# A change to a kernel

A Trainium2 kernel in raw Bass. Each change is traced through the code before it is run; then its result is given, and at the end why.

## The inputs

From the reference program:

~~~python
D_MODEL = 1024
BATCH = 1
SEQ = 256
DEPTH = 1
CHUNK = 64
CONV_DIM = D_MODEL
CONV_WIDTH = 31
GLA_HEADS = 4
GLA_DK = D_MODEL // 2
GLA_DV = D_MODEL
GLA_HK = GLA_DK // GLA_HEADS
GLA_HV = GLA_DV // GLA_HEADS
GATE_RANK = 16
GATE_TAU = 16.0
N_GROUPS = 8
EXPERTS_PER_GROUP = 8
N_EXPERTS = N_GROUPS * EXPERTS_PER_GROUP
TOP_K = 2
D_EXPERT = D_MODEL // 2
MOE_BLOCK = 128
LN_EPS = 1e-5
RMS_EPS = 1e-6
DEEPNORM_ALPHA = (2.0 * DEPTH) ** 0.25
DEEPNORM_BETA = (8.0 * DEPTH) ** -0.25
IN_SPLITS = (CONV_DIM, CONV_DIM, GLA_DK, GLA_DK, GLA_DV, GLA_DV, GATE_RANK, D_MODEL, D_MODEL)
D_IN_PROJ = sum(IN_SPLITS)
N_BRANCH = 4
BRANCH_W = D_MODEL // N_BRANCH
NEG_BIG = -1e30
LOG_FLOOR = 1e-30
HG_HEADS = 4
HG_DK = 128
HG_DV = BRANCH_W // HG_HEADS
POOL_WINDOWS = (2, 4, 8, 16)
POOL_GROUP = BRANCH_W // len(POOL_WINDOWS)
SA_HEADS = 4
SA_DH = BRANCH_W // SA_HEADS
IDX_HEADS = 8
IDX_DH = 64
TOPK_MAX = 256
Q_BLOCK = 128
N_MEM = 256
MEM_HEADS = 4
N_IN = sum(SPLIT_SIZES)
def setup_inputs(seed=0):
    out = dict(first_inputs(seed))
    for name, value in second_inputs(seed + 1).items():
        if name != "x":
            out[name + "_2"] = value
    return out
def setup_inputs(seed=0):
    import zlib
    import numpy as np
    out = dict(_drawn_inputs(seed))
    spreads = {}
    factors = {'b_in': 2.784,
     'conv_b': 3.034,
     'conv_ln_b': 4.501,
     'b_conv_out': 3.788,
     'b_gate_up': 2.757,
     'gla_norm_g': 2.8,
     'b_router_group': 5.668,
     'b_router_expert': 5.751,
     'norm_mem_2': 4.41}
    for name, (base, spread) in spreads.items():
        noise = np.random.default_rng([zlib.crc32(name.encode()), seed]).standard_normal(out[name].shape)
        drawn = base * np.exp(spread * noise) if base else spread * noise
        out[name] = __import__('jax').numpy.asarray(drawn.astype(out[name].dtype))
    for name, factor in factors.items():
        out[name] = (out[name] * factor).astype(out[name].dtype)
    return out
~~~

## The kernel

This version passes the check below. Parts that the changes do not touch are left out, as marked.

~~~python
from contextlib import ExitStack
import numpy as np
import concourse.bass as bass
from concourse import mybir
F32 = mybir.dt.float32
F32R = mybir.dt.float32r
I32 = mybir.dt.int32
ALU = mybir.AluOpType
ACT = mybir.ActivationFunctionType
AX = mybir.AxisListType.X
P = 128
T = 256
TT = T // P
D = 1024
DT = D // P
CHUNK = 64
NC = T // CHUNK
# ... lines 18 to 21 left out
NG, EPG, NE = 8, 8, 64
DE = 512
ET = DE // P
SLOTS = 32
QUAD = 4
NQ = NE // QUAD
ROUNDS = T // SLOTS
HH, HDV = 4, 64
# ... lines 30 to 34 left out
SLOT_COLS = 4096
# ... lines 36 to 66 left out
CON, NCON = columns(CONST_SIZES)
# ... lines 68 to 72 left out
    put = lambda n, v: c.__setitem__((slice(None), slice(CON[n][0], sum(CON[n]))), v)
# ... lines 74 to 103 left out
        self.uses, self.place, self.turn = [0] * 8, {}, 0
# ... lines 105 to 121 left out
class Ring:
    def __init__(self, sem, name, slabs, places):
        self.slabs, self.places, self.last_group = slabs, dict(zip(slabs, places)), {}
        self.landed = {s: sem(f"{name}_landed{s}") for s in sorted(set(places))}
        self.count, self.before, last = {}, {}, {}
# ... lines 127 to 131 left out
    def wait_landed(self, pe, slab):
        pe.wait_ge(self.landed[self.slot(slab)], self.count[slab])
        return self.slot(slab)
    def slot(self, slab):
        return self.places[slab]
    def load(self, sp, banks, slab, dst, src):
        self.wait_free(sp, banks, slab)
        sp.dma_start(dst, src).then_inc(self.landed[self.slot(slab)], 16)
    def wait_free(self, sp, banks, slab):
        if self.before[slab]:
            banks.wait_full(sp, self.last_group[self.before[slab]])
class Line:
    def __init__(self, eng):
        self.eng, self.count = eng, {}
    def done(self, ins, sem):
        ins.then_inc(sem, 1)
        self.count[sem.name] = self.count.get(sem.name, 0) + 1
        self.eng.wait_ge(sem, self.count[sem.name])
    def read(self, ins, banks, group):
        ins.then_inc(banks.free_of(group), 1)
# ... lines 152 to 157 left out
IN_SLABS = ["g0", "a1", "g1", "k", "v0", "v1", "q", "r0", "r1", "ga0", "ga1", "gb0", "gb1"]
# ... lines 159 to 164 left out
class Chip:
    def __init__(self, nc, ctx, d):
# ... lines 167 to 172 left out
        with nc.sbuf_tensor("ring", [P, RING2 * SLOT_COLS], F32) as self.ring:
# ... lines 174 to 185 left out
        self.psum = ctx.enter_context(nc.psum_tensor("psum", [P, 8, 512], F32))
        self.banks1 = self.banks2 = Banks(self.sem, "bank")
# ... lines 188 to 196 left out
    def A(self, slot, cols=2048, at=0):
        if slot >= 4:
            a = (slot - 4) * 2048 + at
            return self.shared[:, a:a + cols]
        return self.arena[:, slot * 2048 + at:slot * 2048 + at + cols]
    def parts(self, slot, cols=2048, at=0):
# ... lines 203 to 209 left out
    def tiles(self, slot, n, w=T, at=0):
# ... lines 211 to 226 left out
    def gain(self, name):
        place = dict(b_out=(self.arena, 2 * 2048 + D), ln1_g=(self.arena, 3 * 2048), ln1_b=(self.arena, 3 * 2048 + D),
                     ln2_g=(self.rowbuf, 0), ln2_b=(self.rowbuf, D), n_mix_post=(self.arena, 3 * 2048),
# ... lines 230 to 232 left out
    def load_gain(self, sp, name):
        sp.dma_start(self.gain(name), self.d["gains"][GAINS.index(name)]).then_inc(self.sem("gains_in"), 16)
    def wait_gain(self, eng, name):
        eng.wait_ge(self.sem("gains_in"), 16 * (GAINS.index(name) + 1))
# ... lines 237 to 248 left out
    def slab(self, slot, k=DT):
        return self.ring_cols(slot * SLOT_COLS, SLOT_COLS).rearrange("p (k n) -> p k n", k=k)
def pe_group(K, pe, banks, group, weights, acts, out=(slice(0, P), slice(0, T)), bias=None):
# ... lines 252 to 265 left out
def pe_slab_tiles(K, pe, banks, ring, slab, groups, acts, first=0, last=True):
    w = K.slab(ring.wait_landed(pe, slab))
# ... lines 268 to 271 left out
        ring.last_group[slab] = groups[-1]
# ... lines 273 to 279 left out
    for half in range(2):
# ... lines 281 to 296 left out
def dve_centre(K, line, banks, group, x, sem):
    b = banks.wait_full(line.eng, group)
    for m in range(DT):
        ins = line.eng.tensor_tensor(x[:, m, :], x[:, m, :], K.psum[:, b, 0:T], ALU.subtract)
        if m < DT - 1:
            line.done(ins, K.sem(sem))
        else:
            line.read(ins, banks, group)
            line.eng.sem_inc(K.sem(sem), 1)
# ... lines 306 to 320 left out
class InSplit:
# ... lines 322 to 325 left out
        self.K = K
# ... lines 327 to 330 left out
    def part(self, n, low):
# ... lines 332 to 334 left out
        slab, i = self.SLABS[n // 4], n % 4
        w = self.K.slab(self.K.ring1.wait_landed(eng, slab))
        return w[:, 2 * i:2 * i + 2, :] if slab in self.ROWS else w[:, :, i * P:(i + 1) * P]
    def wait_read(self, eng, n):
        slab, i = self.SLABS[n // 4], n % 4
        if slab not in self.ROWS:
# ... lines 341 to 344 left out
        else:
            eng.wait_ge(self.K.sem("rows_read"), 3 * self.ROWS.index(slab) + i + 1)
    def high(self, L, n):
        src = self.source(L.eng, n)
        if n >= self.BUFS:
            self.wait_read(L.eng, n - self.BUFS)
        L.done(L.eng.activation(self.part(n, 0), src, ACT.Copy), self.K.sem("in_high"))
    def low(self, L, n):
        src = self.source(L.eng, n)
# ... lines 354 to 358 left out
def block1_pe(K, pe):
    B, R, S = K.banks1, K.ring1, K.sem
# ... lines 361 to 369 left out
    for m in range(4):
        pe.wait_ge(S(f"first_in{m}"), 16)
        b = B.take(pe, f"a{m}")
        for j in range(DT):
            if m == 0 and j % 4 == 0:
                pe.wait_ge(S(f"x_in{j // 4}"), 16)
            ins = pe.matmul(K.psum[:, b, 0:T], w[:, m, j, :], x[:, j, :], start=(j == 0), stop=(j == DT - 1))
        ins.then_inc(B.full[b], 1)
    R.last_group["a0"] = "a3"
    split = InSplit(K)
    def slab_tiles(slab, name, a, some=range(4)):
        for m in some:
# ... lines 382 to 384 left out
            for j in range(DT):
                ins = three_passes(pe, K.psum[:, b, 0:T], [split.part(n, i)[:, j, :] for i in range(2)],
                                   [p[:, j, :] for p in split.x], j == 0, j == DT - 1)
            ins.then_inc(B.full[b], 1)
    pe.wait_ge(S("x_low"), DT)
    for slab, name, a in (("g0", "g", 0), ("a1", "a", 4), ("g1", "g", 4)):
# ... lines 391 to 395 left out
    def rows(slab, name, bias):
# ... lines 397 to 400 left out
        for i in range(4):
# ... lines 402 to 404 left out
            for t in range(TT):
                for j in range(2):
                    xt = [p[:, 2 * i + j, t * P:(t + 1) * P] for p in split.x]
                    ins = three_passes(pe, K.psum[:, banks[t], :], xt, [p[:, j, :] for p in w], False, i == 3 and j == 1)
                if i == 3:
                    ins.then_inc(B.full[banks[t]], 1)
            if i < 3:
                ins.then_inc(S("rows_read"), 1)
# ... lines 413 to 433 left out
        for pair in range(2):
# ... lines 435 to 464 left out
    for pair in range(2):
# ... lines 466 to 473 left out
    pe.drain().then_inc(S("moe_read0"), FREED)
# ... lines 475 to 492 left out
    pe.drain().then_inc(S("moe_read1"), FREED)
    m8 = K.tiles(8, DT)
    for t in range(TT):
        for s in range(2):
            w = K.slab(R.wait_landed(pe, f"wo{s}"))
            b = B.take(pe, f"wo{t}_{s}")
            for j in range(DT):
                if s == t == 0:
                    pe.wait_ge(S("merged1"), j + 1)
                ins = pe.matmul(K.psum[:, b, :], m8[:, j, t * P:(t + 1) * P], w[:, j, :], start=(j == 0),
                                stop=(j == DT - 1))
            ins.then_inc(B.full[b], 1)
            if t == TT - 1:
                R.last_group[f"wo{s}"] = f"wo1_{s}"
    for i in (2, 3):
        pe.drain().then_inc(S(f"moe_read{i}"), FREED)
    V = moe_views(K)
# ... lines 510 to 523 left out
def block1_act(K, act):
    B, S, L = K.banks1, K.sem, K.line("act", act)
    ps = K.psum
    sg = K.tiles(4, DT)
    def evac(group, out, func, bias=0.0, scale=1.0, rows=slice(0, P), cols=slice(0, T)):
        b = B.wait_full(act, group)
        L.read(act.activation(out, ps[rows, b, cols], func, bias=bias, scale=scale), B, group)
# ... lines 531 to 545 left out
        L.done(act.activation(flat, flat, ACT.Ln, bias=1.0), S("soft"))
    def outputs(slab, i):
        if slab in ("g0", "g1"):
# ... lines 549 to 564 left out
        elif slab in ("v0", "v1"):
# ... lines 566 to 571 left out
        elif slab in ("r0", "r1"):
            m = i + 4 * int(slab[1])
            evac(f"r{m}", K.tiles(7, DT)[:, m, :], ACT.Silu, bias=K.v("b_r", m))
        elif slab in ("ga0", "ga1"):
# ... lines 576 to 588 left out
        slab, i = InSplit.SLABS[done // 4], done % 4
# ... lines 590 to 592 left out
        elif slab in ("r0", "r1") and i % 2:
# ... lines 594 to 611 left out
    for m in range(DT):
        L.done(act.activation(K.tiles(4, DT)[:, m, :], K.tiles(3, DT)[:, m, :], ACT.Silu,
                              bias=K.v("cln_b", m), scale=K.v("cln_g", m)), S("conv_act"))
# ... lines 615 to 621 left out
        for half in range(2 - t):
# ... lines 623 to 631 left out
def block1_dve(K, dve):
    B, S, L = K.banks1, K.sem, K.line("dve", dve)
    ps = K.psum
# ... lines 635 to 645 left out
    taps, tap, after, turn = S("taps"), [0] * DT, [0] * DT, [0]
    def some_taps(tiles, n):
        for _ in range(n):
# ... lines 649 to 653 left out
            if w == 0:
                ins = dve.tensor_scalar(conv[:, m, :], u[:, m, 0:T], cw[:, m, 0:1], K.v("conv_b", m), ALU.mult, ALU.add)
            else:
                dve.wait_ge(taps, after[m])
                ins = dve.scalar_tensor_tensor(conv[:, m, :], u[:, m, w:w + T], cw[:, m, w:w + 1], conv[:, m, :],
                                               ALU.mult, ALU.add)
            ins.then_inc(taps, 1)
# ... lines 661 to 679 left out
    def next_state(c):
        if c == 0:
            B.wait_read(dve, "chunk_sum")
        for h in range(GH):
# ... lines 684 to 686 left out
            if c == 0:
                ins = dve.tensor_copy(state[:, h, :], kv)
            else:
                B.wait_full(dve, f"o{c - 1}")
                ins = dve.scalar_tensor_tensor(state[:, h, :], state[:, h, :], dec[:, h, c:c + 1], kv,
# ... lines 692 to 696 left out
        dve.sem_inc(S("state"), 1)
# ... lines 698 to 736 left out
    for pair in range(2):
        norm_heads(pair)
    dve.sem_inc(S("gla_conv"), 1)
    some_taps(range(DT), CW * DT)
    dve.wait_ge(taps, CW * DT)
    dve.sem_inc(S("gla_conv"), 1)
# ... lines 743 to 757 left out
    dve.sem_inc(S("gla_conv"), 1)
# ... lines 759 to 765 left out
    mem, mem_rstd = K.tiles(10, DT), K.A(5, T, 1756)
# ... lines 767 to 801 left out
def block1_sp(K, sp):
    S, R, d = K.sem, K.ring1, K.d
    by_tile = lambda w: w.rearrange("(k p) n -> p k n", p=P)
    first, x = K.first_slab(R), K.tiles(0, DT)
    def load_first(m):
        sp.dma_start(first[:, m].rearrange("p k n -> p (k n)"), d["w_in_first"][m]).then_inc(S(f"first_in{m}"), 16)
# ... lines 808 to 816 left out
    def load(slab):
        if slab in IN_SLABS:
            src = d["w_in"][IN_SLABS.index(slab)]
        else:
            w = dict(co="w_conv_out", go="w_gla_out", wo="w_out")[slab[:2]]
            src = d[w][int(slab[2])]
        before = R.before[slab]
        if before in InSplit.SLABS:
            split.wait_low(sp, split.unit(before) + 3)
        elif before:
            R.wait_free(sp, K.banks1, slab)
        sp.dma_start(K.ring_cols(R.slot(slab) * SLOT_COLS, SLOT_COLS), src).then_inc(R.landed[R.slot(slab)], 16)
# ... lines 829 to 831 left out
    for slab in SLABS1[2:-4]:
# ... lines 833 to 835 left out
    sp.dma_start(K.A(5, NG + NE, 1610)[32:33, :], d["rows"][:, ROW["b_rt"][0]:NROW]).then_inc(S("router_in"), 16)
    sp.wait_ge(S("gla_conv"), GLA_CONV["gla_in"])
    K.banks1.wait_full(sp, "ga7")
    sp.dma_start(K.tiles(10, DT), d["mem"].rearrange("(k p) t -> p k t", p=P)).then_inc(S("second_in"), 16)
    K.load_gain(sp, "b_out")
    for slab in SLABS1[-4:]:
        load(slab)
    K.banks1.wait_full(sp, "conv_var")
    sp.dma_start(K.tiles(1, TT, D), d["x_rows"].rearrange("(t p) n -> p t n", p=P)).then_inc(S("x_rows_in"), 16)
# ... lines 845 to 848 left out
    S, d = K.sem, K.d
# ... lines 850 to 853 left out
CUTS = 2
SLAB_COLS = 2 * SLOT_COLS
SLABS3 = [(name, cut) for name in ("w1", "w3", "w2") for cut in range(CUTS)]
RSLABS = 4
PAIR = 2
USES = PAIR * len(SLABS3) // RSLABS
FREED = 2
PLACES = (4, 2, 0, 6)
MOE_BANK = dict(pick=(6, 7), turn_sel=3, up=(4, 5), turn_h=0, down=(1, 2), put=(6, 7, 4, 5))
def moe_views(K):
    class V:
        x = K.tiles(0, DT)
        x_rows = K.tiles(1, TT, D)
        total = K.tiles(2, TT, D)
# ... lines 868 to 870 left out
        wsel_t = K.A(3, T, 1536)
        hidden = K.A(4, DE)
        hidden_t = K.tiles(4, ET, P, DE)
# ... lines 874 to 877 left out
        chosen = K.tiles(5, TT, NE, 832)
    return V
class MoeRing:
    EXTRA = {1: 0}
    def __init__(self, K):
        self.K = K
    def turn(self, i, first=False):
        return i - (sum(e < i for e in self.EXTRA) if first else len(self.EXTRA))
    def slab(self, t, k):
        place = PLACES[t % RSLABS]
        if place >= RING:
            cols = self.K.A(6 + 2 * (place - RING), SLAB_COLS)
        else:
            cols = self.K.ring_cols(place * SLOT_COLS, SLAB_COLS)
        return cols.rearrange("p (e k n) -> p e k n", e=QUAD, k=k)
    def quarters(self):
# ... lines 894 to 900 stand in the diff
        return self.K.sem(f"moe_landed{t % RSLABS}")
    def passed(self, t):
        return self.K.sem(f"moe_read{t % RSLABS}")
    def index(self, half, name, cut):
        return half * len(SLABS3) + SLABS3.index((name, cut))
    def wait_landed(self, eng, n, t):
        eng.wait_ge(self.landed(t), n * (16 * USES) + 16 * (t // RSLABS + 1))
    def wait_passed(self, eng, n, i):
        t = self.turn(i)
        eng.wait_ge(self.passed(t), n * USES + t // RSLABS + FREED + 1)
def moe_pe(K, pe):
    S, ps, B = K.sem, K.psum, K.banks1
    V = moe_views(K)
    keep_clocked(K, pe, B, "clocked1", 9)
    pe.wait_ge(S("chosen"), 1)
    pe_group(K, pe, B, "before0", [K.c("before")], [V.chosen[:, 0, :]], out=(slice(0, P), slice(0, NE)))
# ... lines 917 to 922 left out
    ring = MoeRing(K)
    def quad(pair, half, first=False):
        n = pair * PAIR + half
        pe.wait_ge(S("sel_built"), n * 4 + 2)
        pe.wait_ge(S("total_added"), n * 4 + 1)
        def pick(a, b):
            for k in range(a, b):
                bank = MOE_BANK["pick"][k // 4]
# ... lines 931 to 938 left out
        for name, bank in zip(("w1", "w3"), MOE_BANK["up"]):
            for cut in range(CUTS):
# ... lines 941 to 949 left out
                else:
                    ring.wait_landed(pe, pair, t)
                w = ring.extra(DT // CUTS) if extra else [ring.slab(t, DT // CUTS)]
                for j in range(DT // CUTS):
                    k = DT // CUTS * cut + j
                    for e in range(QUAD):
                        slots = slice(e * SLOTS, (e + 1) * SLOTS)
                        m = pe.matmul(ps[slots, bank, :], V.picked[:, k, slots], w[e * len(w) // QUAD][:, e % (QUAD // len(w)), j, :],
                                      start=(k == 0), stop=(k == DT - 1))
                if not extra:
                    m.then_inc(ring.passed(t), 1)
            if name == "w1":
                pe.drain().then_inc(S("w1_done"), 1)
        pe.wait_ge(S("sel_built"), n * 4 + 4)
        bank = MOE_BANK["turn_sel"]
        for t in range(TT):
            m = pe.transpose(ps[:, bank, t * P:(t + 1) * P], V.wsel[:, t, :], K.c("ident"))
        m.then_inc(S("sel_turned"), 1)
        pe.wait_ge(S("gated"), n + 1)
        for f in range(ET):
            m = pe.transpose(ps[:, MOE_BANK["turn_h"], f * P:(f + 1) * P], V.hidden[:, f * P:(f + 1) * P],
# ... lines 971 to 998 stand in the diff
    rounds = pe.value_load(K.rounds_int[0:1, 0:1], min_val=1, max_val=ROUNDS)
    with pe.Fori(1, rounds * (NQ // PAIR)) as pair:
        for half in range(PAIR):
            quad(pair, half)
    pe.drain().then_inc(S("moe_over"), 1)
def moe_act(K, act):
    S, ps, B, L = K.sem, K.psum, K.banks1, K.line("act", act)
    V = moe_views(K)
    W = router_views(K)
    act.wait_ge(S("group_below"), 1)
    for t in range(TT):
        L.done(act.activation(W.gexp[:, t, :], W.logits[:, t, 0:NG], ACT.Exp, bias=W.group_max[:, t:t + 1],
                              accum_out=W.gsum[:, t:t + 1]), S("group_exp"))
    act.wait_ge(S("expert_below"), 1)
    for t in range(TT):
        L.done(act.activation(W.eexp[:, t, :], W.masked[:, t, :], ACT.Exp, bias=W.expert_max[:, t:t + 1]), S("expert_exp"))
    L.done(act.activation(K.A(2), K.A(1), ACT.Copy, scale=ALPHA1), S("total_added"))
    act.wait_ge(S("over"), 1)
    L.done(act.activation(W.over, W.over, ACT.Copy, accum_out=W.count), S("rounds_counted"))
    ring, bound = MoeRing(K), act.alloc_register("act_rounds")
    last_of = lambda half, name: ring.index(half, name, CUTS - 1)
    def quad(pair, half):
        n = pair * PAIR + half
        act.wait_ge(S("picked"), n * 2 + 2)
        act.activation(K.A(3, 512, 512), ps[:, MOE_BANK["pick"][1], :], ACT.Copy).then_inc(S("picked_act"), 1)
        if half == 0:
            act.wait_ge(S("rounds_known"), 1)
            act.reg_load(bound, K.rounds_int[0:1, 0:1])
        act.wait_ge(S("w1_done"), n + 1)
        act.activation(V.hidden, ps[:, MOE_BANK["up"][0], :], ACT.Silu).then_inc(S("silu"), 1)
        act.wait_ge(S("sel_turned"), n + 1)
        act.activation(V.wsel_t, ps[:, MOE_BANK["turn_sel"], 0:T], ACT.Copy).then_inc(S("sel_saved"), 1)
        act.wait_ge(S("h_turned"), n + 1)
# ... lines 1032 to 1041 stand in the diff
    rounds = act.value_load(K.rounds_int[0:1, 0:1], min_val=1, max_val=ROUNDS)
    act.wait_ge(S("total_added"), rounds * (NQ * 4) + 1)
    L.done(act.activation(scratch[:, 1, :], y1, ACT.Copy, accum_out=K.stat("squares", 2)), S("row_sums"))
    L.done(act.activation(neg_mean, K.stat("squares", 2), ACT.Copy, scale=-1.0 / D), S("row_sums"))
    L.done(act.activation(scratch[:, 1, :], y1, ACT.Square, bias=neg_mean, accum_out=squares), S("row_sums"))
    act.wait_ge(S("ln2_stats"), 1)
    L.done(act.activation(K.stat("sd", 0), K.stat("mean_var", 1), ACT.Sqrt, bias=K.c("ln_eps")), S("row_sd"))
    L.done(act.activation(K.stat("sd", 1), squares, ACT.Sqrt, bias=K.c("ln_eps"), scale=1.0 / D), S("row_sd"))
    for t in range(TT):
        act.wait_ge(S("x2"), t + 1)
        L.done(act.activation(scratch[:, t, :], x2[:, t, :], ACT.Square, accum_out=K.stat("squares", t)), S("row_squares"))
        L.done(act.activation(K.stat("sd", t), K.stat("squares", t), ACT.Sqrt, bias=K.c("rms_eps"), scale=1.0 / D),
# ... lines 1054 to 1081 left out
def moe_dve(K, dve):
    S, ps, B, L = K.sem, K.psum, K.banks1, K.line("dve", dve)
    V, W = moe_views(K), router_views(K)
# ... lines 1085 to 1094 left out
    dve.sem_inc(S("group_below"), 1)
# ... lines 1096 to 1103 left out
    dve.sem_inc(S("expert_below"), 1)
# ... lines 1105 to 1108 left out
    dve.sem_inc(S("chosen"), 1)
    dve.wait_ge(S("expert_exp"), TT)
    tt(W.eexp, W.eexp, V.chosen, ALU.mult)
    peak(W.sums, W.eexp, ALU.add)
# ... lines 1113 to 1115 left out
    tt(V.weight, W.eexp, last(W.sums, NE), ALU.mult)
    for t in range(TT):
        b = B.wait_full(dve, f"before{t}")
        L.read(dve.scalar_tensor_tensor(V.place[:, t, :], ps[:, b, 0:NE], 1.0, V.chosen[:, t, :], ALU.add, ALU.mult),
               B, f"before{t}")
    b = B.wait_full(dve, "chose")
    L.read(dve.tensor_reduce(W.most, ps[:, b, 0:NE], AX, ALU.max), B, "chose")
# ... lines 1123 to 1131 stand in the diff
        dve.wait_ge(S("sel_built"), n * 4 + 2)
        for t in range(TT):
            dve.tensor_tensor(by_slot(V.wsel[:, t, :]), by_slot(V.sel[:, t, :]),
                              last(V.weight[:, t, bass.ds(first, QUAD)], SLOTS), ALU.mult).then_inc(S("sel_built"), 1)
        dve.wait_ge(S("picked"), n * 2 + 1)
        dve.tensor_copy(K.A(3, 512), ps[:, MOE_BANK["pick"][0], :]).then_inc(S("picked_dve"), 1)
        if half == 0:
            dve.wait_ge(S("rounds_known"), 1)
            dve.reg_load(bound, K.rounds_int[0:1, 0:1])
# ... lines 1141 to 1160 stand in the diff
        L.done(dve.bn_stats(K.stat("bn", 6 * half, 6), total[:, 0, 512 * half:512 * half + 512]), step)
    L.done(dve.bn_aggr(K.stat("mean_var", 0, 2), K.stat("bn", 0, 12)), S("ln2_stats"))
    K.wait_gain(dve, "ln2_b")
    def centred(t, mean, op):
        L.done(dve.scalar_tensor_tensor(x2[:, t, :], total[:, t, :], mean, K.gain("ln2_g"), op, ALU.mult), step)
    def inverse(t, of, sem):
        dve.wait_ge(S("row_sd"), ROW_SD[of] + t + 1)
        L.done(dve.reciprocal(K.stat("rstd", t), K.stat("sd", t)), sem)
    def scaled(t):
        L.done(dve.scalar_tensor_tensor(x2[:, t, :], x2[:, t, :], K.stat("rstd", t), K.gain("ln2_b"),
                                        ALU.mult, ALU.add), S("x2"))
# ... lines 1172 to 1175 left out
    centred(1, K.stat("squares", 3), ALU.add)
# ... lines 1177 to 1181 left out
def moe_pool(K, pool):
    S, B, W, L = K.sem, K.banks1, router_views(K), K.line("pool", pool)
    step = S("pool_steps")
    B.wait_read(pool, "chose")
    L.done(pool.tensor_scalar(W.over, K.c("rounds"), W.most, None, ALU.is_lt), S("over"))
    pool.wait_ge(S("rounds_counted"), 1)
    L.done(pool.tensor_copy(K.rounds_int[:, :], W.count), step)
    pool.sem_inc(S("rounds_known"), 1)
def moe_sp(K, sp):
# ... lines 1191 to 1197 stand in the diff
        sp.wait_ge(ring.passed(t), pair * USES + t // RSLABS + FREED)
# ... lines 1199 to 1210 stand in the diff
    ahead = RSLABS + len(ring.EXTRA)
    load(0, 0, 0, True)
    for n in (0, 1):
        load_extra(n)
    load(2, 0, 0, True)
    load_extra(2)
    for i in (3, 4):
        load(i, 0, 0, True)
# ... lines 1219 to 1222 left out
    rounds = sp.value_load(K.rounds_int[0:1, 0:1], min_val=1, max_val=ROUNDS)
    pairs = NQ // PAIR
    whole = PAIR * len(SLABS3)
    with sp.Fori(0, rounds * pairs - 1) as n:
        for i in range(ahead, whole):
            load(i, (n & (pairs - 1)) * (PAIR * CUTS), n)
# ... lines 1229 to 1239 stand in the diff
class Views2:
    def __init__(self, K):
        half = lambda s, h: K.tiles(s, HH, T, 1024 * h)
        pair = lambda s, q: K.tiles(s, 2, T, 512 * q)
        self.h, self.u = K.tiles(0, TT, D), K.tiles(1, DT)
# ... lines 1245 to 1248 left out
        self.prob = [pair(12, i) for i in range(4)]
        self.prob_t = self.prob
        self.hi, self.hg, self.pz, self.sq = (pair(6, i) for i in range(4))
# ... lines 1252 to 1262 left out
        self.mem = K.tiles(10, DT)
# ... lines 1264 to 1269 left out
class MidSplit:
# ... lines 1271 to 1275 left out
    DEPTH = 4
    def __init__(self, K):
        self.K = K
        whole = lambda a: a.rearrange("p (k t) -> p k t", k=DT)
# ... lines 1280 to 1283 left out
    def part(self, n, low):
        slab, i, _ = self.UNITS[n]
# ... lines 1286 to 1288 left out
    def high(self, L, n):
        slab, i, _ = self.UNITS[n]
        src = self.K.slab(self.K.ring2.wait_landed(L.eng, slab))[:, :, i * P:(i + 1) * P]
        if n >= self.DEPTH:
            self.K.banks2.wait_full(L.eng, self.UNITS[n - self.DEPTH][2])
        L.done(L.eng.activation(self.part(n, 0), src, ACT.Copy), self.K.sem("mid_high"))
    def low(self, L, n):
        slab, i, _ = self.UNITS[n]
        src = self.K.slab(self.K.ring2.slot(slab))[:, :, i * P:(i + 1) * P]
# ... lines 1298 to 1302 left out
class Split:
    def __init__(self, K):
        self.K = K
        whole = lambda s, n, at=0: K.parts(s, n * T, at).rearrange("p (k t) -> p k t", k=n)
# ... lines 1307 to 1310 left out
    def part(self, n, low):
        return self.K.parts(12 + n % PART_BUFS, 1024, 1024 * low)
    def source(self, eng, n):
        K, R = self.K, self.K.ring2
# ... lines 1315 to 1321 left out
    def high(self, L, n):
        K, B, before = self.K, self.K.banks2, n - PART_BUFS
        src = self.source(L.eng, n)
# ... lines 1325 to 1328 left out
        L.done(L.eng.activation(self.shaped(n, 0), src, ACT.Copy), K.sem("unit_high"))
    def low(self, L, n):
        K = self.K
        src = self.source(L.eng, n)
        L.eng.wait_ge(K.sem("unit_high"), n + 1)
        L.done(L.eng.tensor_tensor(self.shaped(n, 1), src, self.shaped(n, 0).bitcast(F32), ALU.subtract),
               K.sem("unit_low"))
def second_pe(K, pe):
    B, R, S, ps = K.banks2, K.ring2, K.sem, K.psum
    V = Views2(K)
# ... lines 1339 to 1350 stand in the diff
        pe.wait_ge(S(f"u_rows{t}"), 1)
        turn_rows(K, pe, B, "turn_u", K.tiles(3, TT, D), t)
    mem_values(1)
    R.last_group["mem"] = "mv1"
    w = K.slab(R.wait_landed(pe, "z0"))
    for m in range(4):
        b = B.take(pe, f"hq{m}")
        for k in range(DT):
            if m == 0 and k % 4 == 0:
                pe.wait_ge(S("u"), 3 + k // 4)
            ins = pe.matmul(ps[:, b, 0:T], w[:, k, m * P:(m + 1) * P], x[:, k, :], start=(k == 0), stop=(k == DT - 1))
        ins.then_inc(B.full[b], 1)
# ... lines 1363 to 1365 left out
    def split_tiles(slab, some=range(4)):
# ... lines 1367 to 1376 left out
        R.last_group[slab] = group
# ... lines 1378 to 1418 left out
        R.last_group[slab] = f"br{i}_{DT - 1}"
    split_tiles("z2", (2, 3))
    level(0)
    first = 6 % mid.DEPTH * P
# ... lines 1423 to 1557 left out
    sp = Split(K)
# ... lines 1559 to 1567 left out
    down = {(t, half): B.take(pe, f"dn{t}_{half}") for t in range(TT) for half in range(2)}
    def down_tile(f, t, halves=(0, 1)):
        n = UNITS_UP + f
        for half in halves:
            cols = slice(512 * half, 512 * half + 512)
            ins = three_passes(pe, ps[:, down[t, half], :], [p[:, f, t * P:(t + 1) * P] for p in sp.hidden],
                               [sp.part(n, i)[:, cols] for i in range(2)], f == 0, f == FT - 1)
            if f == FT - 1:
                ins.then_inc(B.full[down[t, half]], 1)
        return ins
    for f in range(FT):
        pe.wait_ge(S("unit_low"), UNITS_UP + f + 1)
        pe.wait_ge(S("hidden_low"), f + 1)
        ins = down_tile(f, 0)
        if f < FT - PART_BUFS:
            down_tile(f, 1).then_inc(S("down_read"), 1)
    for half in range(2):
        for f in range(FT - PART_BUFS, FT):
            down_tile(f, 1, (half,))
def second_act(K, act):
    B, S, ps, L = K.banks2, K.sem, K.psum, K.line("act", act)
    V = Views2(K)
    def evac(group, out, func=ACT.Copy, bias=0.0, scale=1.0, rows=slice(0, P), cols=slice(0, T), sem=None):
        b = B.wait_full(act, group)
        L.read(act.activation(out, ps[rows, b, cols], func, bias=bias, scale=scale), B, group)
    def squares(out, src, sem):
        L.done(act.activation(out, src, ACT.Square), S(sem))
# ... lines 1595 to 1616 left out
        L.done(act.activation(K.A(4, 1024), K.A(4, 1024), ACT.Exp, scale=-1.0), S("level_exp"))
    def exps(name, masked):
        for h in range(AH):
            act.wait_ge(S(f"{name}_least"), h + 1)
            b = B.place[f"{name}{h}"][0]
            for t in range(TT):
                i = TT * h + t
                src = V.prob[h][:, t, :] if masked else ps[:, b, t * T:(t + 1) * T]
                ins = act.activation(V.prob[h][:, t, :], src, ACT.Exp, bias=V.least[:, i:i + 1],
# ... lines 1626 to 1736 left out
    sp = Split(K)
# ... lines 1738 to 1758 left out
        for half in range(2):
# ... lines 1760 to 1780 left out
        for half in range(2):
# ... lines 1782 to 1788 left out
def second_dve(K, dve):
    B, S, ps, L = K.banks2, K.sem, K.psum, K.line("dve", dve)
    V = Views2(K)
# ... lines 1792 to 1796 left out
    for t in range(TT):
        for half in range(2):
# ... lines 1799 to 1803 left out
            dve.sem_inc(S("u"), 1)
# ... lines 1805 to 1812 left out
    dve.sem_inc(S("lb_below"), 1)
# ... lines 1814 to 1832 left out
    dve.sem_inc(S("forget"), 1)
    for h in range(HH):
        B.wait_read(dve, f"hq{h}")
    dve.sem_inc(S("decayed"), 2)
# ... lines 1837 to 1858 left out
    def merge(i):
        for m in range(DT):
# ... lines 1861 to 1867 left out
            dve.sem_inc(S("merged"), 1)
            count[0] += 1
    def pooling():
# ... lines 1871 to 1873 left out
        src = z
        for i, w in enumerate((1, 2, 4, 8)):
            dst = win[i % 2]
# ... lines 1877 to 1882 left out
            src = dst
# ... lines 1884 to 1895 left out
    def keep_largest(t, a, b):
        top = V.stat(16, 8)
        for i in range(a, b):
            src = V.score if i == 0 else V.work
            L.done(dve.max(top, src[:, t, :]), step)
            L.done(dve.match_replace(V.work[:, t, :], top, src[:, t, :], -3e38), step)
    def kept_mask():
# ... lines 1903 to 1906 left out
        dve.sem_inc(S("kept"), 1)
# ... lines 1908 to 1911 left out
    def decay_level(n, between):
        half = 32 >> n
# ... lines 1914 to 1916 left out
        dve.sem_inc(S("level_below"), 1)
# ... lines 1918 to 1922 left out
    def add_level(n):
        mask = K.c2("level")[:, n * P:(n + 1) * P]
        for t in range(TT):
            g = f"level{n}_{t}"
            b = B.wait_full(dve, g)
            part = att[:, 512 * t:512 * t + 512]
# ... lines 1929 to 1957 left out
    dve.sem_inc(S("hgrn_end"), 1)
# ... lines 1959 to 1961 left out
    dve.sem_inc(S("hgrn_end"), 1)
# ... lines 1963 to 1965 left out
    dve.sem_inc(S("hgrn_end"), 1)
# ... lines 1967 to 1970 left out
    whole = b_all.rearrange("p (h c s) -> p h c s", h=HH, c=NC)
    for c in range(NC - 1):
        b = B.wait_full(dve, f"hkv{c}")
        for h in range(HH):
            kv = ps[:, b, h * HDV:(h + 1) * HDV]
            out = V.state[:, c, h, :]
            if c == 0:
                ins = dve.tensor_copy(out, kv)
            else:
                ins = dve.scalar_tensor_tensor(out, V.state[:, c - 1, h, :], whole[:, h, c, CHUNK - 1:CHUNK], kv,
# ... lines 1981 to 1985 left out
        dve.sem_inc(S("hstate"), 1)
# ... lines 1987 to 2018 left out
    sp = Split(K)
# ... lines 2020 to 2031 left out
    def mixed(t):
        gained(t, 0, 2 + TT + 2 * t + 1)
        rstd(t, 0)
        for half in range(2):
            dve.sem_inc(B.free_of(f"oz{t}_{half}"), 1)
# ... lines 2037 to 2040 left out
    def u_low(t):
        for half in range(2):
# ... lines 2043 to 2045 left out
            part = [p[:, 4 * half:4 * half + 4, t * P:(t + 1) * P] for p in sp.u]
            L.read(dve.tensor_tensor(part[1], ps[:, b, :].rearrange("p (k t) -> p k t", k=4), part[0].bitcast(F32),
                                     ALU.subtract), B, g)
            dve.sem_inc(S("u_low"), 1)
# ... lines 2050 to 2058 left out
    for n in range(PART_BUFS, UNITS):
        sp.low(L, n)
        f = n - PART_BUFS - FT
        if 0 <= f < FT:
# ... lines 2063 to 2066 left out
            dve.sem_inc(S("hidden"), 1)
# ... lines 2068 to 2074 left out
    for t in range(TT):
        for half in range(2):
# ... lines 2077 to 2080 left out
            if half == 0:
                ts(K.stat("part", t), K.stat("squares", 2 * t), 1.0 / D, RMS_EPS, ALU.mult, ALU.add, S("row_part"))
        dve.wait_ge(S("row_sd"), ROW_SD["last"] + t + 1)
        L.done(dve.reciprocal(K.stat("rstd", t), K.stat("sd", t)), step)
        for half in range(2):
            cols = slice(512 * half, 512 * half + 512)
            stt(out[:, t, cols], out[:, t, cols], K.stat("rstd", t), V.h[:, t, cols], ALU.mult, ALU.add, S("out"))
def second_sp(K, sp):
    S, R, B, d = K.sem, K.ring2, K.banks2, K.d
    by_tile = lambda w: w.rearrange("(k p) n -> p k n", p=P)
# ... lines 2091 to 2097 stand in the diff
          .then_inc(R.landed[R.slot(f"z{i}")], 16)
        if i == 1:
            sp.dma_start(K.A(11, NCON2), d["consts2"]).then_inc(S("second_in"), 16)
            B.wait_full(sp, "mv1")
            sp.dma_start(K.A(10, DT * (ADH + IH), 1024), d["w_rows_2"]).then_inc(S("pool_w_in"), 16)
        if i == 0:
            sp.wait_ge(S("moe_over"), 1)
            sp.dma_start(Views2(K).pool_w, d["pool_w_2"].rearrange("(a b) c d -> (b c) a d", b=2)).then_inc(S("pool_w_in"), 16)
    def gates(i, *halves):
        for s in halves or (0, 1):
            load(f"gate{i}_{s}", by_tile(d["w_gate_2"][i])[:, :, 512 * s:512 * s + 512])
    def branches(first):
        src = d["w_branch_2"].rearrange("(a b) (k p) n -> b p a k n", b=2, p=P)[first]
        slab = f"br{first}{first + 2}"
        R.wait_free(sp, B, slab)
        view = K.slab(R.slot(slab), 4)
        for a in range(2):
            sp.dma_start(view[:, 2 * a:2 * a + 2, :], src[:, a]).then_inc(R.landed[R.slot(slab)], 16)
# ... lines 2116 to 2126 left out
        load(f"o{s}", by_tile(d["w_out_2"])[:, :, 512 * s:512 * s + 512])
    def load_split(i, slab, src, k):
        slot = R.slot(slab)
# ... lines 2130 to 2133 left out
        sp.dma_start(K.slab(slot, k)[:, 0:src.shape[1], :], src).then_inc(R.landed[slot], 16)
# ... lines 2135 to 2138 left out
        load_split(i, f"ff{i}", by_tile(d["w_ffn_gate_up_2"])[:, :, 512 * i:512 * i + 512], DT)
    for i in range(6):
        load_split(11 + i, f"dn{i}", by_tile(d["w_ffn_down_2"])[:, 4 * i:min(4 * i + 4, FT), :], 4)
# ... lines 2142 to 2144 left out
def host_arrays(inputs):
# ... lines 2146 to 2161 left out
    out = {
        "x": by_partition(a["x"][0].T), "x_rows": a["x"][0], "mem": np.ascontiguousarray(a["mem_2"][0].T),
# ... lines 2164 to 2167 left out
        "w_router": np.concatenate([a["w_router_group"][0], a["w_router_expert"][0]], 1),
        "consts": con, "consts2": con2,
        "gains": np.stack([np.broadcast_to(gains[n].reshape(1, D), (P, D)) for n in GAINS]),
    }
    for n in ("w1", "w3", "w2"):
        e, k, w = a[n].shape[1:]
# ... lines 2174 to 2181 stand in the diff
    out["w_in_f"] = by_partition(w[:, O_F:O_F + RANK])
    for n in ("w_conv_out", "w_gla_out", "w_out"):
        out[n] = np.stack([by_partition(a[n][0][:, 512 * i:512 * i + 512]) for i in range(2)])
    w = a["w_in_2"][0]
    sk, sv, iq, ik = (w[:, c:c + n] for c, n in ((Z_SK, ADH), (Z_SK + ADH, ADH), (Z_SK + 2 * ADH, 4 * P), (Z_IQ3 + P, ADH)))
    iw, mq = w[:, Z_IQ3 + P + ADH:Z_IQ3 + P + ADH + IH], w[:, Z_IQ3 + P + ADH + IH:N_IN2]
    slabs = [w[:, 512 * i:512 * i + 512] for i in range(4)]
# ... lines 2189 to 2196 stand in the diff
          "w_out", "w1", "w3", "w2", "w_in_2", "w_rows_2", "w_gate_2", "w_branch_2", "w_out_2", "pool_w_2", "w_mem_kv_2",
          "w_ffn_gate_up_2", "w_ffn_down_2")
def two_blocks(nc, d, out):
    with ExitStack() as ctx:
        K = Chip(nc, ctx, d)
        block = ctx.enter_context(nc.Block())
# ... lines 2203 to 2221 left out
        def _(sp):
# ... lines 2223 to 2225 left out
            for t in range(TT):
                for half in range(2):
                    cols = slice(512 * half, 512 * half + 512)
                    sp.wait_ge(K.sem("out"), 2 * t + half + 1)
                    sp.dma_start(out[t * P:(t + 1) * P, cols], K.tiles(1, TT, D)[:, t, cols]).then_inc(K.sem("stored"), 16)
# ... lines 2231 to 2242 left out
~~~

## The check

Each version is built for the chip and then run in the instruction-level simulator with its race detector on. The run must end, and the outputs must be finite and agree with the reference within bounds. A version can fail by a data race, a semaphore race, a deadlock, NaN or inf, wrong values, a read of memory that it has not written, or a refusal by the build. The simulator fills memory that was never written with NaN and refuses most reads of bytes that still belong to an earlier tile.

## Change 1, to the kernel above

~~~diff
--- before.py
+++ after.py
@@ -894,7 +894,7 @@
         K = self.K
         return K.rowbuf[:, :], K.A(11), K.A(4), K.A(0)
     def last_down(self, t):
-        return self.slab(t, 1).rearrange("p e k n -> p (e k n)").rearrange("p (j e n) -> p e j n", j=2, e=QUAD)
+        return self.slab(t, 1).rearrange("p e k n -> p (e k n)").rearrange("p (c j e n) -> p c j e n", c=2, j=2, e=QUAD)
     def extra(self, k):
         return [a.rearrange("p (e k n) -> p e k n", e=1, k=k) for a in self.quarters()]
     def landed(self, t):
@@ -971,28 +971,38 @@
                              K.c("ident"))
         m.then_inc(S("h_turned"), 1)
         pe.wait_ge(S("h_saved"), n + 1)
-        for cut in range(CUTS):
-            i = ring.turn(ring.index(half, "w2", cut), first)
-            ring.wait_landed(pe, pair, i)
-            w = ring.last_down(i) if cut == CUTS - 1 else ring.slab(i, ET // CUTS)
-            for j in range(ET // CUTS):
-                f = ET // CUTS * cut + j
-                if cut == CUTS - 1 and j == 1:
-                    pe.wait_ge(S("w2_tail"), n * 16 + 16)
-                for c, bank in enumerate(MOE_BANK["down"]):
-                    for e in range(QUAD):
-                        slots = slice(e * SLOTS, (e + 1) * SLOTS)
-                        m = pe.matmul(ps[slots, bank, :], V.hidden_t[:, f, slots], w[:, e, j, c * 512:(c + 1) * 512],
-                                      start=(f == 0), stop=(f == ET - 1))
-            m.then_inc(ring.passed(i), 1)
+        def down(c, f, w):
+            for e in range(QUAD):
+                slots = slice(e * SLOTS, (e + 1) * SLOTS)
+                m = pe.matmul(ps[slots, MOE_BANK["down"][c], :], V.hidden_t[:, f, slots], w(e), start=(f == 0),
+                              stop=(f == ET - 1))
+            return m
+        def put(c):
+            for t in range(TT):
+                pe.matmul(ps[:, MOE_BANK["put"][2 * c + t], :], V.wsel_t[:, t * P:(t + 1) * P],
+                          V.y[:, c * 512:c * 512 + 512], start=True, stop=True).then_inc(S("put"), 1)
+        i = ring.turn(ring.index(half, "w2", 0), first)
+        ring.wait_landed(pe, pair, i)
+        w = ring.slab(i, ET // CUTS)
+        for f in range(ET // CUTS):
+            for c in range(2):
+                m = down(c, f, lambda e: w[:, e, f, c * 512:(c + 1) * 512])
+        m.then_inc(ring.passed(i), 1)
+        i = ring.turn(ring.index(half, "w2", 1), first)
+        ring.wait_landed(pe, pair, i)
+        w1 = ring.last_down(i)
+        down(0, 2, lambda e: w1[:, 0, 0, e, :])
+        pe.wait_ge(S("w2_piece1"), n * 16 + 16)
+        down(0, 3, lambda e: w1[:, 0, 1, e, :]).then_inc(S("down0"), 1)
+        pe.wait_ge(S("w2_piece2"), n * 16 + 16)
+        down(1, 2, lambda e: w1[:, 1, 0, e, :])
         pe.wait_ge(S("sel_saved"), n + 1)
         pe.wait_ge(S("y_dve"), n + 1)
+        put(0)
+        pe.wait_ge(S("w2_piece3"), n * 16 + 16)
+        down(1, 3, lambda e: w1[:, 1, 1, e, :]).then_inc(ring.passed(i), 1)
         pe.wait_ge(S("y_act"), n + 1)
-        for j, bank in enumerate(MOE_BANK["put"]):
-            t, half_d = divmod(j, 2)
-            m = pe.matmul(ps[:, bank, :], V.wsel_t[:, t * P:(t + 1) * P], V.y[:, half_d * 512:half_d * 512 + 512],
-                          start=True, stop=True)
-            m.then_inc(S("put"), 1)
+        put(1)
     for half in range(PAIR):
         quad(0, half, True)
     pe.wait_ge(S("rounds_known"), 1)
@@ -1032,10 +1042,13 @@
         act.activation(K.A(4, DE, DE), ps[:, MOE_BANK["turn_h"], :], ACT.Copy).then_inc(S("h_saved"), 1)
         ring.wait_passed(act, pair, last_of(half, "w2"))
         act.activation(K.A(4, 512, 1536), ps[:, MOE_BANK["down"][1], :], ACT.Copy).then_inc(S("y_act"), 1)
+    act.sem_inc(S("round_moved"), 1)
     with act.Fori(0, bound) as r:
         with act.Fori(0, NQ // PAIR) as q:
             for half in range(PAIR):
                 quad(r * (NQ // PAIR) + q, half)
+        act.wait_ge(S("sel_built"), (r + 1) * (NQ * 4))
+        act.activation(K.A(5, TT * NE, 576), K.A(5, TT * NE, 576), ACT.Copy, bias=-float(SLOTS)).then_inc(S("round_moved"), 1)
     x2, scratch, u_rows = K.tiles(0, TT, D), K.tiles(4, TT, D), K.tiles(3, TT, D)
     act.preload_act_table(ACT.Sqrt)
     y1, neg_mean, squares = V.total[:, 1, :], K.stat("squares", 3), K.stat("part", 0)
@@ -1123,9 +1136,11 @@
     by_slot = lambda ap: ap.rearrange("p (e s) -> p e s", e=QUAD)
     ring, bound = MoeRing(K), dve.alloc_register("dve_rounds")
     last_of = lambda half, name: ring.index(half, name, CUTS - 1)
-    def quad(pair, q, half):
+    def quad(pair, r, q, half):
         n = pair * PAIR + half
         first = q * (PAIR * QUAD) + half * QUAD
+        if half == 0:
+            dve.wait_ge(S("round_moved"), r + 1)
         for t in range(TT):
             dve.tensor_tensor(by_slot(V.sel[:, t, :]), wide(K.c("slot_iota"), QUAD),
                               last(V.place[:, t, bass.ds(first, QUAD)], SLOTS), ALU.is_equal).then_inc(S("sel_built"), 1)
@@ -1141,20 +1156,17 @@
         dve.wait_ge(S("silu"), n + 1)
         ring.wait_passed(dve, pair, last_of(half, "w3"))
         dve.tensor_tensor(V.hidden, V.hidden, ps[:, MOE_BANK["up"][1], :], ALU.mult).then_inc(S("gated"), 1)
-        ring.wait_passed(dve, pair, last_of(half, "w2"))
+        dve.wait_ge(S("down0"), n + 1)
         dve.tensor_copy(K.A(4, 512, 1024), ps[:, MOE_BANK["down"][0], :]).then_inc(S("y_dve"), 1)
         for j, bank in enumerate(MOE_BANK["put"]):
             dve.wait_ge(S("put"), n * 4 + j + 1)
-            part = K.A(2, 512, 512 * j)
+            part = V.total[:, j % TT, 512 * (j // TT):512 * (j // TT) + 512]
             dve.tensor_tensor(part, part, ps[:, bank, :], ALU.add).then_inc(S("total_added"), 1)
         dve.wait_ge(S("total_added"), n * 4 + 5)
     with dve.Fori(0, bound) as r:
         with dve.Fori(0, NQ // PAIR) as q:
             for half in range(PAIR):
-                quad(r * (NQ // PAIR) + q, q, half)
-        ins = dve.tensor_scalar(K.A(5, TT * NE, 576), K.A(5, TT * NE, 576), -float(SLOTS), None, ALU.add)
-        ins.then_inc(S("round_moved"), 1)
-        dve.wait_ge(S("round_moved"), r + 1)
+                quad(r * (NQ // PAIR) + q, r, q, half)
     dve.sem_inc(S("puts_read"), 1)
     total, x2, u_rows = V.total, K.tiles(0, TT, D), K.tiles(3, TT, D)
     for half in range(2):
@@ -1191,7 +1203,7 @@
     S, d = K.sem, K.d
     ring = MoeRing(K)
     w = {name: d[name].rearrange("s p n -> p s n") for name in ("w1", "w3", "w2")}
-    def load(i, first, pair, start=False):
+    def load(i, first, pair, start=False, final=False):
         t = ring.turn(i, start)
         i %= PAIR * len(SLABS3)
         name, cut = SLABS3[i % len(SLABS3)]
@@ -1199,12 +1211,15 @@
         sp.sem_inc(S("set_wanted"), 1)
         dst = ring.slab(t, 1).rearrange("p e k n -> p k (e n)")
         src = w[name][:, bass.ds(first + (i // len(SLABS3) * CUTS + cut), 1), :]
-        if (name, cut) == SLABS3[-1]:
-            h = SLAB_COLS // 2
-            sp.dma_start(dst[:, :, 0:h], src[:, :, 0:h]).then_inc(ring.landed(t), 16)
-            sp.dma_start(dst[:, :, h:], src[:, :, h:]).then_inc(S("w2_tail"), 16)
-        else:
+        if not final:
             sp.dma_start(dst, src).then_inc(ring.landed(t), 16)
+            if (name, cut) == SLABS3[-1]:
+                for piece in (1, 2, 3):
+                    sp.sem_inc(S(f"w2_piece{piece}"), 16)
+            return
+        for piece in range(4):
+            h = slice(SLAB_COLS // 4 * piece, SLAB_COLS // 4 * piece + SLAB_COLS // 4)
+            sp.dma_start(dst[:, :, h], src[:, :, h]).then_inc(S(f"w2_piece{piece}") if piece else ring.landed(t), 16)
     def load_extra(n):
         name, cut = SLABS3[1]
         sp.dma_start(ring.quarters()[n], d[name][cut, :, 2048 * n:2048 * n + 2048]).then_inc(S("extra_landed"), 16)
@@ -1229,11 +1244,8 @@
         for i in range(whole, whole + ahead):
             load(i, ((n + 1) & (pairs - 1)) * (PAIR * CUTS), n)
     for i in range(ahead, whole):
-        load(i, (pairs - 1) * (PAIR * CUTS), rounds * pairs - 1)
-    for name in ("ln2_g", "ln2_b"):
-        K.load_gain(sp, name)
-    for i in (1,):
-        sp.wait_ge(ring.passed(i), rounds * pairs * USES + FREED)
+        load(i, (pairs - 1) * (PAIR * CUTS), rounds * pairs - 1, final=i == whole - 1)
+    sp.wait_ge(ring.passed(1), rounds * pairs * USES + FREED)
     sp.sem_inc(S("set_wanted"), 1)
 GATES = 16
 LEVEL_ORDER = [6, 0, 1, 2, 3, 4, 5]
@@ -1339,12 +1351,13 @@
     names = lambda n, a, c: [f"{n}{m}" for m in range(a, a + c)]
     x = V.u
     pe.wait_ge(S("mem_normed"), DT)
-    w = K.slab(R.wait_landed(pe, "mem"))
+    w = K.slab(R.wait_landed(pe, "mem"), 2 * DT)
     for m in range(2):
         pe_group(K, pe, B, f"mk{m}", [w[:, k, m * P:(m + 1) * P] for k in range(DT)], [V.mem[:, k, :] for k in range(DT)])
     def mem_values(t):
         pe_group(K, pe, B, f"mv{t}", [V.mem[:, k, t * P:(t + 1) * P] for k in range(DT)],
-                 [w[:, k, 256:512] for k in range(DT)])
+                 [w[:, DT + k, :] for k in range(DT)])
+    pe.wait_ge(S("mem_values_in"), 16)
     mem_values(0)
     pe.wait_ge(S("puts_read"), 1)
     for t in range(TT):
@@ -2091,7 +2104,12 @@
     def load(slab, src, k=DT):
         view = K.slab(R.slot(slab), k)
         R.load(sp, B, slab, view[:, 0:src.shape[1], 0:src.shape[2]], src)
-    load("mem", by_tile(d["w_mem_kv_2"]))
+    R.wait_free(sp, B, "mem")
+    mem = K.slab(R.slot("mem"), 2 * DT)
+    sp.dma_start(mem[:, 0:DT, :], d["w_mem_kv_2"][0]).then_inc(R.landed[R.slot("mem")], 16)
+    for name in ("ln2_g", "ln2_b"):
+        K.load_gain(sp, name)
+    sp.dma_start(mem[:, DT:, :], d["w_mem_kv_2"][1]).then_inc(S("mem_values_in"), 16)
     for i in range(6):
         R.wait_free(sp, B, f"z{i}")
         sp.dma_start(K.ring_cols(R.slot(f"z{i}") * SLOT_COLS, SLOT_COLS), d["w_in_2"][i])\
@@ -2174,8 +2192,9 @@
         cuts = a[n][0].reshape(NQ, QUAD, CUTS, k // P // CUTS, P, w)
         out[n] = cuts.transpose(0, 2, 4, 1, 3, 5).reshape(NQ * CUTS, P, SLAB_COLS)
         if n == "w2":
-            half = out[n].reshape(NQ, CUTS, P, QUAD, 2, D)
-            half[:, CUTS - 1] = half[:, CUTS - 1].transpose(0, 1, 3, 2, 4).reshape(NQ, P, QUAD, 2, D)
+            by_cut = out[n].reshape(NQ, CUTS, P, SLAB_COLS)
+            pieces = by_cut[:, CUTS - 1].reshape(NQ, P, QUAD, 2, 2, D // 2).transpose(0, 1, 4, 3, 2, 5)
+            by_cut[:, CUTS - 1] = pieces.reshape(NQ, P, SLAB_COLS)
     w = a["w_in"][0]
     out["w_in"] = np.stack([by_partition(w[:, IN_COLS[n]:IN_COLS[n] + 512]) for n in IN_SLABS])
     out["w_in_first"] = np.stack([by_partition(w[:, O_A + m * P:O_A + (m + 1) * P]) for m in range(4)])
@@ -2189,8 +2208,9 @@
     slabs += [np.concatenate([sk, sk, iq[:, :3 * P]], 1), np.concatenate([iq[:, 3 * P:], ik, ik, mq], 1)]
     out["w_in_2"] = np.stack([by_partition(s) for s in slabs])
     out["w_rows_2"] = by_partition(np.concatenate([sv, iw], 1))
+    out["w_mem_kv_2"] = a["w_mem_kv_2"][0].reshape(DT, P, 2, 2 * P).transpose(2, 1, 0, 3)
     for n in ("w_gate_2",
-              "w_branch_2", "w_out_2", "pool_w_2", "w_mem_kv_2", "w_ffn_gate_up_2", "w_ffn_down_2"):
+              "w_branch_2", "w_out_2", "pool_w_2", "w_ffn_gate_up_2", "w_ffn_down_2"):
         out[n] = a[n][0]
     return {n: np.ascontiguousarray(v) for n, v in out.items()}
 INPUTS = ("x", "x_rows", "mem", "vecs", "rows", "gains", "consts", "consts2", "w_router", "w_in", "w_in_first", "w_in_f", "w_conv_out", "w_gate_up", "w_gla_out",
~~~

### Trace

1. Hunks in the diff's order.
   - `last_down`: view becomes `p c j e n` over the 8192-column slab.
   - `moe_pe`: the w2 matmuls are split by output half c (banks 1, 2), with new sems `down0`, `w2_piece1..3`. `put(0)` goes to banks 6, 7 before the last piece, `put(1)` to banks 4, 5 after.
   - `moe_act`: one `round_moved` inc, then a per-round wait on `sel_built` and an in-place subtraction of 32 from A(5) columns 576..703.
   - `moe_dve`: waits `round_moved` at half 0, waits `down0` instead of the w2 slab, remaps `part`, loses its own shift.
   - `moe_sp`: the last w2 cut is one DMA plus three `sem_inc`s, except the final slab, which is four DMAs. The ln2 gains leave.
   - `second_pe`, `second_sp`: "mem" slab as 16x256, two DMAs, new sem `mem_values_in`, ln2 gains loaded between them.
   - Host: w2 cut 1 and `w_mem_kv_2` relaid.

2. Does the w2 layout agree on both sides? Before the host's relaying, the row order per partition is e(4), k(2), n(1024). The host reshapes to (NQ,P,4,2,2,512) as q,p,e,k,c,n, and `transpose(0, 1, 4, 3, 2, 5)` gives q,p,c,k,e,n. The view `(c j e n)` with c=2, j=2, e=4 leaves n=8192/16=512. `w1[:, 1, 0, e, :]` is c=1, k=0, at columns 4096+512e, inside piece 2 (4096..6143). Pieces 0, 1, 2, 3 are (c,j) = (0,0), (0,1), (1,0), (1,1). PE uses them in that order as f=2, 3 for c=0, then f=2, 3 for c=1. `by_cut` is a reshape of a contiguous array, so the assignment reaches `out[n]`. Layout agrees.

3. Can PE read a piece before it lands? A non-final load is one DMA on `landed(t)`, and the three incs fire at once on SP. PE first does `ring.wait_landed(pe, pair, i)`, whose count covers the whole slab, so the early piece counts prove nothing and need prove nothing. For the final slab piece 0 bumps `landed`, pieces 1..3 their own sems. The last n is rounds*16-1, and its wait is 16*rounds*16: all previous quads gave 16 each by SP, the last 16 comes only from that piece's DMA.

4. Is each quad counted exactly once? `ahead` = 4+1 = 5, so the opening loads are 0..4 and hold no w2 cut 1. Each loop trip loads 5..11 (both i=5 and i=11), then 12..16, which wrap to 0..4. The tail loads 5..11 with `final=i == whole - 1`, that is 11, whose name is SLABS3[5], w2 cut 1. With one round there are 7 trips plus the tail: 16 quads. Each sem gets 256, and quad 15 waits for 256. For n=0 the wait is 16, met by i=5. No wait can be met by a wrong mix, since a later inc follows the earlier ones on SP.

5. PE banks. For cut 0, f=0, 1 go to c=0, 1 with start at f=0. The lambdas are called inside the loop, so late binding of f and c does not bite. Bank 1 gets f=0..3 with stop at 3, and bank 2 likewise. `put(0)` lies between bank 2's f=2 and f=3; it starts groups in banks 6 and 7, and per the Trainium skill's PSUM page a start flag clears bits only in its own bank, so bank 2's partial survives.

6. Is a bank still being read when written? Bank 1 is read by DVE after `down0` n+1, set on the last e of (c=0, f=3); PE then writes only bank 2 and others. The next quad's bank 1 write follows PE's `y_dve` wait. Bank 2 is read by ACT after `passed` of the last slab, and PE waits `y_act` before `put(1)`. Banks 6 and 7 were pick outputs: PE waits `sel_saved`, which comes after the ACT evacuation in ACT's queue, and `y_dve`, after DVE's pick copy. Banks 4 and 5 were read by Silu and by the gating product, and `gated` was waited for before the h transposes. Next quad's pick begins with `total_added >= n*4+1`, which counts all four adds of the quad before (one from ACT plus four each). Holds.

7. Do the `put` numbers match? `put(0)`: t=0 bank 6, t=1 bank 7; `put(1)`: banks 4, 5. DVE j=0..3 reads 6, 7, 4, 5 into `total[:, j % 2, 512*(j // 2)]`: (t0,c0), (t1,c0), (t0,c1), (t1,c1). Same pairs. `V.y[:, 0:512]` needs only `y_dve`, columns 512.. need `y_act`; both waits stand before their readers. DVE's y copy of quad n+1 follows its waits on all four puts of n.

8. Shift of `place` on ACT: does it race DVE's reads? DVE reads place in `is_equal`, each bumping `sel_built`; 4 incs a quad, 16 quads, 64 a round. ACT waits (r+1)*64, so all reads of round r are complete. DVE in round r+1 waits `round_moved >= r+2`: 1 from the opening `sem_inc` plus r+1 shifts. Round 0 waits 1, round 1 waits 2, and the second count cannot exist before DVE has done round 0's reads of place. The first write of place is DVE's own, and ACT's first touch follows `sel_built` 64.

9. Can the shift deadlock or be refused? ACT reaches it after `y_act` of the round's last quad, which does not need the next round; DVE waits only in the next round. `ACT.Copy` with an immediate bias of -32.0 computes in+bias in SBUF fp32, legal, and small integers stay exact. DVE's old trailing wait also vanished: after the last round ACT may still be writing A(5,576..703) while DVE runs `bn_stats`. The printed following DVE writes go to K.stat, slot 0 and so on. ACT's own later results, which DVE awaits through `row_sd`, come after the shift in ACT's FIFO. Where K.stat lies is left out. The `pool_w` DMA follows `moe_over`, which orders neither the old DVE shift nor the new ACT one; its placement is also left out.

10. SP gains. `rowbuf` also holds quarter 0 of the extra slab, read by PE in the first quad. SP's `passed(1)` wait for the last pair now precedes the gains, so that read is long over. Does DVE's `wait_gain("ln2_b")` hang? SP passes `passed(1)` once the last w2 cut 0 is read (i=10, turn 9, 9%4=1), then the "mem" load. None of this needs DVE's tail. The order ln2_g, ln2_b on `gains_in` is kept, though lines between `moe_sp` and `second_sp` are left out.

11. Mem slab. Host `reshape(8,128,2,256).transpose(2, 1, 0, 3)` gives [2,128,8,256]; each half matches `mem[:, 0:8, :]` and `mem[:, 8:16, :]`. Keys use k<8 with 128-column slices of 256; values use `w[:, DT + k, :]`, the old columns 256..511. The first DMA bumps `landed` by 16 as the old one did, and the second bumps `mem_values_in`, which PE awaits before `mem_values(0)`. `last_group["mem"]` stays mv1, so reuse of the slot waits for both halves.

12. Four sems net are added (`down0`, three pieces and `mem_values_in`, less `w2_tail`). The total cannot be formed from the printed lines.

13. Weighing: no printed line gives a fault. The riskiest new access is ACT's in-place shift of `place`, closed by `sel_built` at 64 per round and DVE's `round_moved` wait; next comes the early read of w2 pieces, closed by `landed` and the piece counts. The forecast is that the version passes, with the unseen reuse of A(5) and the semaphore total as remaining risks.

Verdict before the run: it passes the check (chance of passing: 82 in 100).

### Result

The version passed the check.

## Why change 1 passed

A near version failed with a semaphore race:

~~~text
SemaphoreRace: PE (I-2198) waits for semaphore $166 w2_tail >= 736, which can be met by SP (I-9974) (incremented it to 736) and also by SP (I-9976) (incremented it to 768): on hardware the wait may pass after either.
~~~

From that version to this one:

~~~diff
--- before.py
+++ after.py
@@ -993,12 +993,12 @@
         w1 = ring.last_down(i)
         down(0, 2, lambda e: w1[:, 0, 0, e, :])
-        pe.wait_ge(S("w2_tail"), n * 48 + 16)
+        pe.wait_ge(S("w2_piece1"), n * 16 + 16)
         down(0, 3, lambda e: w1[:, 0, 1, e, :]).then_inc(S("down0"), 1)
-        pe.wait_ge(S("w2_tail"), n * 48 + 32)
+        pe.wait_ge(S("w2_piece2"), n * 16 + 16)
         down(1, 2, lambda e: w1[:, 1, 0, e, :])
         pe.wait_ge(S("sel_saved"), n + 1)
         pe.wait_ge(S("y_dve"), n + 1)
         put(0)
-        pe.wait_ge(S("w2_tail"), n * 48 + 48)
+        pe.wait_ge(S("w2_piece3"), n * 16 + 16)
         down(1, 3, lambda e: w1[:, 1, 1, e, :]).then_inc(ring.passed(i), 1)
         pe.wait_ge(S("y_act"), n + 1)
@@ -1137,7 +1137,9 @@
     ring, bound = MoeRing(K), dve.alloc_register("dve_rounds")
     last_of = lambda half, name: ring.index(half, name, CUTS - 1)
-    def quad(pair, q, half):
+    def quad(pair, r, q, half):
         n = pair * PAIR + half
         first = q * (PAIR * QUAD) + half * QUAD
+        if half == 0:
+            dve.wait_ge(S("round_moved"), r + 1)
         for t in range(TT):
             dve.tensor_tensor(by_slot(V.sel[:, t, :]), wide(K.c("slot_iota"), QUAD),
@@ -1163,8 +1165,7 @@
         dve.wait_ge(S("total_added"), n * 4 + 5)
     with dve.Fori(0, bound) as r:
-        dve.wait_ge(S("round_moved"), r + 1)
         with dve.Fori(0, NQ // PAIR) as q:
             for half in range(PAIR):
-                quad(r * (NQ // PAIR) + q, q, half)
+                quad(r * (NQ // PAIR) + q, r, q, half)
     dve.sem_inc(S("puts_read"), 1)
     total, x2, u_rows = V.total, K.tiles(0, TT, D), K.tiles(3, TT, D)
@@ -1214,9 +1215,10 @@
             sp.dma_start(dst, src).then_inc(ring.landed(t), 16)
             if (name, cut) == SLABS3[-1]:
-                sp.sem_inc(S("w2_tail"), 48)
+                for piece in (1, 2, 3):
+                    sp.sem_inc(S(f"w2_piece{piece}"), 16)
             return
         for piece in range(4):
             h = slice(SLAB_COLS // 4 * piece, SLAB_COLS // 4 * piece + SLAB_COLS // 4)
-            sp.dma_start(dst[:, :, h], src[:, :, h]).then_inc(S("w2_tail") if piece else ring.landed(t), 16)
+            sp.dma_start(dst[:, :, h], src[:, :, h]).then_inc(S(f"w2_piece{piece}") if piece else ring.landed(t), 16)
     def load_extra(n):
         name, cut = SLABS3[1]
~~~

The easiest place to break was the final w2 slab. With `final`, `load` issues four DMAs back to back and PE waits for them one at a time. The line that keeps this right is `.then_inc(S(f"w2_piece{piece}") if piece else ring.landed(t), 16)`: each semaphore has one DMA of that slab in flight. The last 16 of the wait `n * 16 + 16` can therefore come only from the piece about to be read. Earlier quads add their 16 with `sp.sem_inc`, issued on SP before that DMA.

The near version sent pieces 1 to 3 to one `w2_tail`. At quad 15 the base is 15*48 = 720. Piece 1's wait is 736, and the three DMAs carry the count to 736, 752 and 768. The message names the wait at 736 and the increments to 736 and 768, the latter likely piece 3's. Completion order is open, so the wait could pass on another piece's increments.

The rule comes from the message ("on hardware the wait may pass after either"). The Trainium skill's DMA page agrees: two DMAs in flight that share one semaphore can fill each other's count, so each in-flight slot needs its own.

The near version also had the `round_moved` wait elsewhere; the message does not concern it.

The trace in hindsight. The forecast was right. Step 3 decided it: "the last 16 comes only from that piece's DMA". Step 4's reason, that "a later inc follows the earlier ones on SP", holds here, where SP's own increments come before the one DMA of each semaphore; issue order alone would not be enough: the near version's DMAs were also issued in order on SP. One DMA per semaphore closes it.

Steps 9, 10 and 12 rested partly on left-out lines; step 8 also needs the unprinted view of `V.place`. The pass settles, for the checked input, the build's semaphore total and the reuse of A(5). The near message's 736 as a final-slab DMA increment implies one round there (15*48+16), so if the check uses the same input, the wait `round_moved` at 2 was not run. The chip was not run.

To carry over. When one slab load is split into several DMAs that the consumer awaits piece by piece, check that each piece in flight has its own semaphore; issue order on SP does not make thresholds on a shared one safe.
